# A change to a kernel

A Trainium2 kernel in raw Bass. Each change is traced through the code before it is run; then its result is given, and at the end why.

## The inputs

From the reference program:

~~~python
D_MODEL = 1024
BATCH = 1
SEQ = 256
DEPTH = 1
DEC_BATCH = 1
DEC_SEQ = 64
PAST_LEN = 128
CHUNK = 64
QBLOCK = 128
GLA_HEADS = 4
GLA_DK = D_MODEL // 8
GLA_DV = D_MODEL // 4
GLA_LOW_RANK = 16
GLA_TAU = 16.0
SB_HEADS = 16
SB_DH = D_MODEL // SB_HEADS
N_GROUPS = 4
EXPERTS_PER_GROUP = 8
N_EXPERTS = N_GROUPS * EXPERTS_PER_GROUP
TOP_K_IN_GROUP = 2
EXPERT_FF = D_MODEL // 2
DEEPNORM_ALPHA = (2.0 * DEPTH) ** 0.25
DEEPNORM_BETA = (8.0 * DEPTH) ** -0.25
LN_EPS = 1e-5
GLA_QK = GLA_HEADS * GLA_DK
GLA_V = GLA_HEADS * GLA_DV
SB_W = SB_HEADS * SB_DH
IN_SPLITS = (GLA_QK, GLA_QK, GLA_V, GLA_V, GLA_LOW_RANK, SB_W, SB_W, SB_W, D_MODEL, D_MODEL)
IN_WIDTH = sum(IN_SPLITS)
IN_OFFSETS = tuple(int(o) for o in np.cumsum(IN_SPLITS)[:-1])
kernel_name = "streaming_gla_stickbreak_hmoe"
~~~

The reference program's inputs, by name, type and shape:

~~~text
x_prompt: float32 [1, 256, 1024]
x_sample: float32 [1, 64, 1024]
cache_sb_k: float32 [1, 1, 128, 16, 64]
cache_sb_v: float32 [1, 1, 128, 16, 64]
state_gla: float32 [1, 1, 4, 128, 256]
c_prompt: float32 [1, 1024]
c_sample: float32 [1, 1024]
w_cond: float32 [1, 1024, 6144]
b_cond: float32 [1, 6144]
w_in: float32 [1, 1024, 8208]
w_gla_a2: float32 [1, 16, 512]
b_gla_a: float32 [1, 512]
gla_norm_g: float32 [1, 4, 256]
w_branch_a: float32 [1, 1024, 1024]
w_branch_b: float32 [1, 1024, 1024]
w_out: float32 [1, 1024, 1024]
ln1_g: float32 [1, 1024]
ln1_b: float32 [1, 1024]
w_group: float32 [1, 1024, 4]
b_group: float32 [1, 4]
w_router: float32 [1, 1024, 32]
b_router: float32 [1, 32]
w_exp_gate: float32 [1, 32, 1024, 512]
w_exp_up: float32 [1, 32, 1024, 512]
w_exp_down: float32 [1, 32, 512, 1024]
ln2_g: float32 [1, 1024]
ln2_b: float32 [1, 1024]
~~~

## The kernel

This version passes the check below. Parts that the changes do not touch are left out, as marked.

~~~python
from contextlib import ExitStack
import concourse.bass as bass
from concourse import mybir
F32 = mybir.dt.float32
F32R = mybir.dt.float32r
BF16 = mybir.dt.bfloat16
I32 = mybir.dt.int32
ALU = mybir.AluOpType
ACT = mybir.ActivationFunctionType
AXX = mybir.AxisListType.X
P = 128
D = 1024
KT = D // P
SEQ, DSEQ, PAST = 256, 64, 128
T = SEQ + DSEQ
TR = (128, 128, 64)
TC = (slice(0, 128), slice(128, 256), slice(256, 320))
GH, DK, DV = 4, 128, 256
# ... lines 19 to 21 left out
E = NG * EPG
# ... lines 23 to 28 left out
FAR = 1e4
SKIP = 100000
SLOTS = 64
OVER = (2 * T) // SLOTS
ROUNDS = -(-T // SLOTS) - 1
CB = 512
CW = KT * CB
DENSE_RING = 2
HI_SLOT, COND_SLOT = 2, 3
RING = 9
LAST_ORDER = (0, 2, 1)
LEVELS = 8
SLOT_TURNS = (0, 11, 22, 32, 43, 54)
OUT_SLOTS = (7, 8)
EXTRA_SLOT = RING
NORM_BANKS = ((3, 4), (5, 6), (3, 4))
# ... lines 45 to 47 left out
def projection_groups():
    groups, chunks, turns = [], [], []
    def chunk(matrix, col, slot=None):
# ... lines 51 to 53 left out
    def cond(c, slot=None):
# ... lines 55 to 61 left out
    def project(name, i, matrix, first, engine="act"):
# ... lines 63 to 73 left out
    for name, first, n in (("qa", 0, 4), ("ka", 512, 4), ("va", 1024, 8)):
# ... lines 75 to 77 left out
    for name, first in (("qb", 3088), ("kb", 4112), ("vb", 5136)):
# ... lines 79 to 82 left out
    for name, first in (("ga", 2048), ("gta", 6160), ("gtb", 7184)):
# ... lines 84 to 97 left out
GROUPS, DENSE = projection_groups()
ND = len(DENSE)
PROJ_BANKS = 3
PROJECTIONS = [n for n, g in enumerate(GROUPS) if g[0] not in EXTRA + ("lra", "out")]
def group_index(name, i):
    return [g[:2] for g in GROUPS].index((name, i))
def taken_count(upto, engine):
    return sum(g[2] == engine for g in GROUPS[:upto + 1])
def build(nc, a, out):
    ctx = ExitStack()
    with ctx:
        def sb(name, shape, dt=F32, stack=ctx):
            return stack.enter_context(nc.sbuf_tensor(name, shape, dt))
        def sem(name):
            return ctx.enter_context(nc.semaphore(name))
        ident = sb("ident", [P, P])
        ones = sb("ones", [P, P])
# ... lines 115 to 118 left out
        ident_b = sb("ident_b", [P, P], BF16)
        mask_sb = sb("mask_sb", [P, 512], BF16)
        slot_iota = sb("slot_iota", [P, 3 * SLOTS])
        e_iota = sb("e_iota", [P, 3, E])
# ... lines 123 to 129 stand in the diff
        silu_c = sb("silu_c", [P, KT, 32])
        mod = sb("mod", [P, 6 * KT, 2])
# ... lines 132 to 226 left out
        h2T = sb("h2T", [P, KT, T], F32, s3)
# ... lines 228 to 231 left out
        x1 = sb("x1", [P, 3, D])
# ... lines 233 to 235 left out
        ones_b = sb("ones_b", [P, P], BF16)
        tri_b = sb("tri_b", [P, P], BF16)
# ... lines 238 to 243 left out
        oh2 = sb("oh2", [P, 3, E])
        chosen = sb("chosen", [P, 3, E], BF16)
        pos = sb("pos", [P, 3, E])
        val = sb("val", [P, 3, E])
        rep = sb("rep", [P, 3, ROUNDS, E], BF16)
# ... lines 249 to 253 left out
        onehot = sb("onehot", [P, 3, 2 * SLOTS])
        pcol = sb("pcol", [P, 3])
        vcol = sb("vcol", [P, 3, 4])
# ... lines 257 to 261 left out
        xrow = [sb(f"xrow{i}", [P, CB]) for i in range(3)]
        xg = hf[:, 1, 0:CB].rearrange("p (q c s) -> p q c s", q=4, c=2)
        gs = hf[:, 0, 0:FF]
        xg_first = gf_rows[:, 0, 0:CB].rearrange("p (q c s) -> p q c s", q=4, c=2)
# ... lines 266 to 283 stand in the diff
            h_dve h_act h_pool hi_ready lo_ready lra_hi lra_lo h_moved ob_hi_ready ob_lo_ready cond_in
            proj_ready taken_act taken_dve xla_ps la_ready b_ps b_ready dec_ready exp_ready pd_ready lev_ps
            lev_taken lev_added kd_ready ke_ready ke_t ket_ready st_ps st_ready qe_ready go_ps go_ready ck_t
# ... lines 287 to 295 stand in the diff
        chunk_in = [sem(f"chunk_in{i}") for i in range(RING + 1)]
# ... lines 297 to 299 left out
            def add(self, ins):
                self.n += 1
                return ins.then_inc(self.s, 1)
            def done(self):
                self.eng.wait_ge(self.s, self.n)
# ... lines 305 to 307 left out
        def arrived(i):
            slot = DENSE[i][2]
# ... lines 310 to 312 left out
        def expert_use(s, turn):
            before = sum(c[2] == s for c in DENSE) if s != COND_SLOT else 0
# ... lines 315 to 323 left out
        def fin_bank(t, c):
            return bank[((0, 4), (2, 6), (7, 5))[t][c]][0:TR[t], :]
        block = ctx.enter_context(nc.Block())
        @block.sync
        def _(sp):
            def expert_chunk(e, q, slot):
                s = chunk_in[slot]
                dst = ring[slot]
# ... lines 332 to 342 left out
            def freed(i):
                before = [n for n in range(i) if DENSE[n][2] == DENSE[i][2]]
                if DENSE[i][2] == EXTRA_SLOT:
                    return freed(i - 1)
                if DENSE[i][2] in OUT_SLOTS:
                    return group_index("bb", KT - 1) + 1
# ... lines 349 to 355 stand in the diff
                    sp.wait_ge(*consumed(before[-1]))
# ... lines 357 to 368 stand in the diff
            sp.wait_ge(S["stored"], 32)
            expert_chunk(1, 0, 6)
            sp.wait_ge(*consumed(ND - 2))
            expert_chunk(0, 1, 1)
            expert_chunk(1, 1, 7)
            sp.wait_ge(*consumed(ND - 1))
# ... lines 375 to 410 left out
                sp.sem_inc(S["sp_passed"], 1)
# ... lines 412 to 425 left out
        def _(pool):
            ch = Chain(pool, S["pool_chain"])
            def select(t, pattern, base, cm, fill, op=ALU.is_ge):
                ch.done()
                ch.add(pool.affine_select(out=t, in_=t, compare_op=op, fill=fill, base=base, pattern=pattern,
                                          channel_multiplier=cm))
# ... lines 432 to 436 left out
            select(ident[:, :], [[-1, P]], 0, 1, 1.0, ALU.not_equal)
            ch.done()
# ... lines 439 to 445 stand in the diff
            select(neg_tri[:, :], [[-1, P]], 0, 1, 0.0)
            select(tri_strict[:, :], [[1, P]], -1, -1, 0.0)
            select(tri_tau[:, 0:P], [[1, P]], 0, -1, 0.0)
# ... lines 449 to 455 stand in the diff
                view = levels[:, n, :].rearrange("p (b c) -> p b c", c=size)
# ... lines 457 to 489 left out
            def rest(upto):
                while rests[0] < min(upto, len(PROJECTIONS)):
                    n = rests[0]
                    slot, c = DENSE[GROUPS[PROJECTIONS[n]][3]][2], slice((n % 4) * P, (n % 4 + 1) * P)
# ... lines 494 to 524 left out
            pool.dma_start(x1[:, 0:2, :], a["x_prompt"][0].rearrange("(t p) d -> p t d", p=P)).then_inc(S["x1_in"], 16)
            pool.dma_start(x1[0:64, 2, :], a["x_sample"][0]).then_inc(S["x1_in"], 16)
# ... lines 527 to 529 left out
            rest(PROJECTIONS.index(group_index("ba", 0)) + 4)
            pool.dma_start(b_route[:, 0:NG], a["b_group"][0].partition_broadcast(P)).then_inc(S["x1_in"], 16)
            pool.dma_start(b_route[:, NG:NG + E], a["b_router"][0].partition_broadcast(P)).then_inc(S["x1_in"], 16)
# ... lines 533 to 538 stand in the diff
                    pool.wait_ge(S["xg_t"], n - 2)
                if not isinstance(n, int):
# ... lines 541 to 576 left out
            pool.wait_ge(S["plan_ready"], 1)
# ... lines 578 to 582 left out
                pool.nop()
# ... lines 584 to 599 stand in the diff
                pool.wait_ge(S["normed_first"], c + 1)
                pool.tensor_tensor(x1[:, 0, h], x1[:, 0, h], ln2[:, 0, h], ALU.mult).then_inc(S["scaled_first"], 1)
                pool.wait_ge(S["scaled_first"], c + 1)
                pool.tensor_tensor(x1[:, 0, h], x1[:, 0, h], ln2[:, 1, h], ALU.add).then_inc(S["fin_ready0"], 1)
        @block.scalar
        def _(act):
# ... lines 606 to 616 left out
            def take(name, i):
# ... lines 618 to 638 left out
                elif name in ("vat", "vbt"):
                    dst = va if name == "vat" else vb
                    X.activation(dst[:, 0:2, i * P:i * P + P], src[:, 0:2 * P].rearrange("p (t d) -> p t d", t=2), ACT.Copy)
                    ins = X.activation(dst[0:64, 2, i * P:i * P + P], src[0:64, 2 * P:3 * P], ACT.Copy)
                else:
                    dst = {"ga": ga, "gta": gta, "gtb": gtb}[name]
# ... lines 645 to 664 left out
            def modulate(k):
                for g_, c in ((0, slice(0, SEQ)), (1, slice(SEQ, T))):
                    ch.add(X.activation(htmp[k][:, c], htmp[k][:, c], ACT.Identity, bias=mod[:, k, g_:g_ + 1],
                                        scale=mod[:, KT + k, g_:g_ + 1]))
# ... lines 669 to 776 left out
            first = PROJECTIONS.index(g[0])
# ... lines 778 to 800 left out
            for j in range(KT):
# ... lines 802 to 808 left out
                X.activation(m_hi[:, j, :], gta[:, j, :], ACT.Copy).then_inc(S["m_hi_ready"], 1)
            high_out(7)
            def modulated(t, c):
                g_, m = t // 2, TR[t]
                act.wait_ge(S["norm_t"], 2 * t + c + 1)
                for j in range(4):
                    k = 4 * c + j
                    last = X.activation(h2T[:, k, TC[t]], bank[NORM_BANKS[t][c]][:, j * P:j * P + m], ACT.Identity,
                                        bias=mod[:, 24 + k, g_:g_ + 1], scale=mod[:, 32 + k, g_:g_ + 1])
                last.then_inc(S["h2_act"], 1)
            def modulated_rows(n):
                t, c = divmod(n, 2)
                act.wait_ge(S["hb_t"], n + 1)
                dst = hf[0:TR[t], t, :].rearrange("r (b p q) -> r p b q", b=2, q=4)[:, 64 * c:64 * c + 64]
# ... lines 823 to 848 left out
            def silu(n, gs=gs):
                act.wait_ge(S["gu_ps"], n + 1)
# ... lines 851 to 864 stand in the diff
# ... lines 865 to 868 left out
            for e in range(3 + (E - 7) // 3 * 3, E - 1):
                silu(e)
                if e + 2 in slot_rows:
                    act.wait_ge(S["slots_ps"], e + 5 - E)
                    X.activation(slot_rows[e + 2], bank[7][:, 0:T], ACT.Copy).then_inc(S["slots_ready"], 1)
# ... lines 874 to 886 left out
            for i, t in enumerate(LAST_ORDER):
                act.wait_ge(S["nrm_sum"], 9 + i)
                deviation(t, 1)
                if i == 1:
                    act.wait_ge(S["shift_ready"], 1)
                    for c in range(2):
                        X.activation(x1[:, 0, c * CB:c * CB + CB], fin_bank(0, c), ACT.Identity, bias=shift[:, 0:1],
                                     scale=rstd[:, 0:1]).then_inc(S["normed_first"], 1)
            for t in (2, 0, 1):
                act.wait_ge(*((S["fin_ready"], LAST_ORDER.index(t)) if t else (S["fin_ready0"], 2)))
                dst = out["y_prompt"][0][t * P:t * P + P, :] if t < 2 else out["y_sample"][0]
# ... lines 898 to 900 left out
        def _(pe):
# ... lines 902 to 923 left out
            def idle_products(b, count):
                for _ in range(count):
                    mm(b[:, :], ident_b[:, :], mask_sb[:, :], start=True, stop=True)
# ... lines 927 to 1150 left out
            def turn_keys(n):
                t, c = divmod(n, 2)
                b = bank[5 + n % 3]
                if n >= 3:
                    pe.wait_ge(S["kb_tok"], n - 2)
                elif n == 0:
                    pe.wait_ge(S["w_ready"], SH)
# ... lines 1158 to 1170 stand in the diff
                feat(ob_hi, ob_lo, None if i else "ob_lo_ready")
# ... lines 1172 to 1179 stand in the diff
                    pe.wait_ge(S["oa_ready"], i - 1)
                else:
                    pe.wait_ge(S["o_taken"], KT)
                for t in range(3):
# ... lines 1184 to 1193 stand in the diff
                if n < 2:
# ... lines 1195 to 1229 left out
            pe.wait_ge(S["taken_dve"], taken_count(group_index("out", 5), "dve"))
# ... lines 1231 to 1234 left out
            turn_modulated(1)
# ... lines 1236 to 1242 stand in the diff
            for n in range(2, 6):
                turn_modulated(n)
            def first_rows():
                pe.wait_ge(S["hb_ready"], 6)
                pe.wait_ge(S["onehot_ready"], 1)
# ... lines 1248 to 1253 left out
            def index(n):
                pe.wait_ge(S["onehot_ready"], n + 1)
                pe.wait_ge(S["vcol_ready"], n + 1)
                if not isinstance(n, int) or n:
                    pe.wait_ge(S["sidx_ready"], n)
                if isinstance(n, int) and n in slot_rows:
                    if n == E - 1:
                        pe.wait_ge(S["slots_ready"], 1)
                    for t in range(3):
                        m = TR[t]
                        last = nc.tensor.transpose(bank[7][:, TC[t]], onehot[0:m, t, :], ident[0:m, 0:m])
                    last.then_inc(S["slots_ps"], 1)
                for t in range(3):
# ... lines 1267 to 1287 stand in the diff
                    pe.wait_ge(S["first_in"], 1)
                else:
                    pe.wait_ge(S[f"gathered{b}"], uses - 16 if b == 0 else uses)
                if not isinstance(n, int):
                    pe.sem_inc(S["pe_passed"], 1)
                quarters = xrow[b][:, :].rearrange("r (p q) -> r q p", q=4)
# ... lines 1294 to 1296 left out
            def gate_up(n, s, turn, xg=xg, ks=range(KT)):
                pe.wait_ge(S["xg_ready"], n + 1)
                pe.wait_ge(chunk_in[s], turn(s))
                pe.wait_ge(chunk_in[s + 1], turn(s + 1))
                for k in ks:
                    for q in range(2):
                        last = mm(bank[1][64 * q:64 * q + 64, :], xg[:, k % 4, k // 4, :],
                                  ring[s + q][:, k * FF:k * FF + FF], start=(k == 0), stop=(k == KT - 1),
                                  skip_group_check=True)
# ... lines 1306 to 1338 left out
            pe.wait_ge(S["flag_ready"], 1)
            mm(bank[4][:, 0:1], tri_strict[:, :], flags[:, 0:1], start=True, stop=True).then_inc(S["xr_ps"], 1)
            gate_up(0, 0, use_0, xg_first, range(KT // 2, KT))
            pe.wait_ge(S["pick_ready"], 1)
# ... lines 1343 to 1355 stand in the diff
            down(0, 0, use_0)
# ... lines 1357 to 1366 left out
            def add_rows(e, t, start, stop):
                pe.wait_ge(S["ys_ready"], e + 1)
                pe.wait_ge(S["slots_ready"], e + 3 - E)
                for c in range(2):
                    half = slice(64 * c, 64 * c + 64)
                    last = mm(fin_bank(t, c), slot_rows[e][half, TC[t]], ystage[e % 3][half, :], start=start, stop=stop,
                              skip_group_check=True)
                return last
# ... lines 1375 to 1378 left out
            with pe.If(n_over > 0):
# ... lines 1380 to 1385 left out
                    down(i + E, 0, use)
# ... lines 1387 to 1401 stand in the diff
            ch = Chain(dve, S["dve_chain"])
# ... lines 1403 to 1440 left out
                V.tensor_scalar(mod[:, 32:40, :], mod[:, 32:40, :], 1.0, None, ALU.add).then_inc(S["mod_ready"], 1)
# ... lines 1442 to 1450 left out
            for j in range(2):
# ... lines 1452 to 1457 left out
                first = KT + 4 * j
# ... lines 1459 to 1600 left out
                V.tensor_copy(kbtok[0:TR[t], t, c * 512:c * 512 + 512], bank[5 + n % 3][0:TR[t], :]).then_inc(S["kb_tok"], 1)
# ... lines 1602 to 1608 left out
            dve.wait_ge(S["taken_act"], taken_count(group_index("ct", 11), "act"))
            take_mod(16, 32)
            ch.add(V.tensor_copy(ones_b[:, :], ones[:, :]))
            ch.add(V.tensor_copy(tri_b[:, :], tri_strict[:, :]))
            ch.add(V.memset(lg[:, :, :], 0.0))
# ... lines 1614 to 1624 stand in the diff
                    .then_inc(S["oa_lo_ready"], 1)
            def out_rest(q):
                dve.wait_ge(S["wo_hi"], q + 1)
                raw, hi, lo = out_piece(q)
                V.tensor_tensor(lo, raw, hi.bitcast(F32), ALU.subtract).then_inc(S["wo_lo"], 1)
            def m_rest(j):
# ... lines 1631 to 1650 stand in the diff
                V.scalar_tensor_tensor(out=ga[:, j, :], in0=bank[3 + j % 2][:, 0:T], scalar=cols[:, 64 + j:65 + j],
                                       in1=ga[:, j, :], op0=ALU.mult, op1=ALU.mult).then_inc(S["oa_ready"], 1)
# ... lines 1653 to 1659 stand in the diff
                dve.wait_ge(S["proj_ready"], n + 1)
                ins = V.tensor_tensor(gta[:, j, :], bank[n % PROJ_BANKS][:, 0:T], gta[:, j, :], ALU.mult)
                ins.then_inc(S["taken_dve"], 1)
                dve.wait_ge(S["taken_dve"], KT + j + 1)
# ... lines 1664 to 1675 left out
                V.tensor_tensor(hf[0:m, t, h], bank[n % PROJ_BANKS][0:m, :], gm_rows[0:m, t // 2, h], ALU.mult)                    .then_inc(S["taken_dve"], 1)
# ... lines 1677 to 1692 left out
            def mixed(t, n):
# ... lines 1694 to 1696 left out
                tile_stats(3 + t, x1[0:TR[t], t, :], TR[t]).then_inc(S["nrm_sum"], 1)
            def normed(t, n):
                m = TR[t]
# ... lines 1700 to 1705 stand in the diff
# ... lines 1706 to 1716 left out
# ... lines 1717 to 1726 stand in the diff
            dve.wait_ge(S["lg_ready"], 2)
            def op(ins):
                ch.add(ins)
                ch.done()
            gl, el = lg[:, :, 0:NG], lg[:, :, NG:NG + E]
            def wide(col, n):
                return col.unsqueeze(2).to_broadcast([P, 3, n])
# ... lines 1734 to 1740 left out
            V.tensor_tensor(r4[0][:, :, :], gl, wide(r1[:, 0, :], NG), ALU.subtract).then_inc(S["ex_in"], 1)
            op(V.tensor_scalar(r4[2][:, :, :], r4[3][:, :, :], 1.0, -NEG, ALU.subtract, ALU.mult))
            selm, tmp32, oh1 = (r[:, :, :] for r in r32)
            for t in range(3):
                ch.add(V.tensor_tensor(r32[0][:, t, :].rearrange("p (g e) -> p g e", g=NG),
                                       lg[:, t, NG:NG + E].rearrange("p (g e) -> p g e", g=NG),
                                       r4[2][:, t, :].unsqueeze(2).to_broadcast([P, NG, EPG]), ALU.add))
            ch.done()
            first_max(selm, e_iota[:, :, :], E, r1[:, 1, :], tmp32, oh1)
# ... lines 1750 to 1772 stand in the diff
                else:
                    V.tensor_scalar(pcol[:, :], src, shift, None, ALU.subtract).then_inc(S["pcol_ready"], 1)
                dve.wait_ge(S["pcol_ready"], n + 1)
                for t in range(3):
                    last = V.tensor_scalar(onehot[:, t, :], slot_iota[:, SLOTS - turn:3 * SLOTS - turn], pcol[:, t:t + 1], None, ALU.is_equal)
                last.then_inc(S["onehot_ready"], 1)
            def indexed(n, r):
                dve.wait_ge(S["index_ps"], n + 1)
# ... lines 1781 to 1796 stand in the diff
            def gated(n, gs=gs):
                dve.wait_ge(S["gs_ready"], n + 1)
                V.tensor_tensor(gs[0:SLOTS, :], gs[SLOTS:P, :], bank[1][SLOTS:P, :], ALU.mult).then_inc(S["hrow_ready"], 1)
            def turned(n):
                dve.wait_ge(S["he_t"], n + 1)
                V.tensor_copy(he[:, :, :].rearrange("p f s -> p (f s)"), bank[6][:, 0:FT * SLOTS]).then_inc(S["he_ready"], 1)
            def step(n, r, b, before, ahead=True):
# ... lines 1804 to 1808 left out
# ... lines 1809 to 1815 stand in the diff
# ... lines 1816 to 1821 left out
            shares(0).then_inc(S["vcol_ready"], 1)
            op(V.tensor_copy(q_rep[:, :], q_iota[:, 1:2].to_broadcast([P, P])))
            for t in range(3):
                last = V.tensor_copy(rep[:, t, :, :], chosen[:, t, :].unsqueeze(1).to_broadcast([P, ROUNDS, E]))
            last.then_inc(S["rep_in"], 1)
            indexed(0, 0)
            dve.wait_ge(S["count_ps"], 1)
            V.tensor_tensor(flags[:, 0:1], bank[6][:, 0:1], q_iota[:, 1:2], ALU.is_gt).then_inc(S["flag_ready"], 1)
            gathered(0, xg_first)
            one_hots(1, 1, None, SLOT_TURNS[1])
            indexed(1, 1)
            dve.wait_ge(S["xr_ps"], 1)
            op(V.tensor_copy(flags[:, 1:2], bank[4][:, 0:1]))
            V.tensor_scalar(pick[:, :], x_iota[:, :], flags[:, 1:2], flags[:, 0:1], ALU.is_equal, ALU.mult)\
                .then_inc(S["pick_ready"], 1)
            dve.wait_ge(S["plan_ps"], 1)
# ... lines 1838 to 1840 left out
            V.tensor_copy(plan_i[0:1, 2 * OVER:2 * OVER + 1], bank[4][0:1, 128:129]).then_inc(S["plan_ready"], 1)
            one_hots(2, 2, None, SLOT_TURNS[2])
            gated(0, gs_first)
# ... lines 1844 to 1852 stand in the diff
            rows_out(0, 0, 0, None)
            step(1, 3, 1, None)
            step(2, 4, 2, None)
            with dve.Fori(0, (E - 3) // 6) as it:
                for r in range(3, 9):
# ... lines 1858 to 1869 stand in the diff
            with dve.If(n_over > 0):
                rows_out(E - 1, (E - 1) % 6, (E - 1) % 3, (E - 1) // 3)
                dve.wait_ge(S["scattered0"], 16 * USES[0])
                with dve.Fori(0, n_over) as i:
                    e = dve.value_load(plan_i[0:1, bass.ds(i, 1)], min_val=0, max_val=E - 1)
                    dve.wait_ge(S["scattered2"], i * 16 + 16 * USES[2])
                    one_hots(i + E, e, first_slot[:, bass.ds(i, 1)], 0)
                    indexed(i + E, 0)
                    gathered(i + E)
# ... lines 1879 to 1889 stand in the diff
                dve.wait_ge(S["fin_ps"], i + 1)
                for c in range(2):
                    ch.add(V.bn_stats(stats[0:m, t, 6 * c:6 * c + 6], fin_bank(t, c)))
                ch.done()
                V.bn_aggr(mv[0:m, t, :], stats[0:m, t, :]).then_inc(S["nrm_sum"], 1)
            def final_rows(i, t):
                m = TR[t]
                dve.wait_ge(S["nrm_sum"], 9 + i)
                for c in range(2):
                    h = slice(c * CB, c * CB + CB)
                    ch.add(V.scalar_tensor_tensor(out=x1[0:m, t, h], in0=fin_bank(t, c), scalar=mv[0:m, t, 0:1],
                                                  in1=ln2[0:m, 0, h], op0=ALU.subtract, op1=ALU.mult))
# ... lines 1902 to 1907 stand in the diff
            reciprocal(9, 0, 1)
            V.tensor_scalar(shift, mv[:, 0:1, 0], rstd[:, 0:1], -1.0, ALU.mult, ALU.mult).then_inc(S["shift_ready"], 1)
            dve.wait_ge(S["ln2_in"], 32)
# ... lines 1911 to 1935 left out
~~~

## The check

Each version is built for the chip and then run in the instruction-level simulator with its race detector on. The run must end, and the outputs must be finite and agree with the reference within bounds. A version can fail by a data race, a semaphore race, a deadlock, NaN or inf, wrong values, a read of memory that it has not written, or a refusal by the build. The simulator fills memory that was never written with NaN and refuses most reads of bytes that still belong to an earlier tile.

## Change 1, to the kernel above

~~~diff
--- before.py
+++ after.py
@@ -123,7 +123,6 @@
         g_iota = sb("g_iota", [P, 3, NG])
         tokval = sb("tokval", [P, 3])
         half_base = sb("half_base", [P, 1])
-        valid = sb("valid", [P, 3])
         q_iota = sb("q_iota", [P, 2])
         x_iota = sb("x_iota", [P, OVER])
         cols = sb("cols", [P, 72])
@@ -266,18 +265,18 @@
         gs_first = gf_rows[:, 0, CB:CB + FF]
         ystage = [sb(f"ystage{i}", [P, CB]) for i in range(3)]
         he = sb("he", [P, FT, SLOTS])
-        diag = ystage[1]
+        gate_cols = ystage[1]
         gate_slot = hf[:, 2, 0:512]
         slot_rows = {E - 2: hf[:, 1, CB:CB + T], E - 1: hf[:, 0, CB:CB + T]}
         zero_rows = gf_rows[:, 0, 0:CB]
         shift = mv[:, 8:9, 0]
         gate_base, gate_step = gf_rows[:, 1, 0:CB], gf_rows[:, 1, CB:2 * CB]
-        gate_diag = (ystage[0], ystage[1], ystage[2], gate_step)
         share_all = r32[0]
         gm_rows = gf_rows
         comb = [ring[3 + t // 2][:, (t % 2) * 2 * D:(t % 2 + 1) * 2 * D] for t in range(3)]
         ln2 = ring[5][:, 0:2 * D].rearrange("p (a d) -> p a d", a=2)
         ybuf = nc.dram_tensor("expert_rows", [4 * T, CB], F32, kind="Internal").ap()
+        gate_buf = nc.dram_tensor("gate_rows", [4, D], F32, kind="Internal").ap()
         hbuf = nc.dram_tensor("expert_inputs", [2 * T, CB], F32, kind="Internal").ap()
         bank = [ctx.enter_context(nc.psum_tensor(f"bank{i}", [P, 512], F32)) for i in range(8)]
         names = """const_ready rows_in x_in lra_in misc_in vecs_in x1_in cols_t silu_ready mod_ready xn_ready xn_t xt_ready
@@ -287,9 +286,9 @@
             ck_ready z_ready l_ready sp_ready rest_ready w_ready o_ready o_taken kb_t kb_tok on_ready on_t
             wo_hi wo_lo oa_ready oa_hi_ready oa_lo_ready sig_ready m_ready m_hi_ready m_lo_ready norm_ready
             norm_t hf_out gathered0 gathered1 gathered2 sidx_ready h2_dve h2_act lg_ps lg_ready ex_in ex_out rank_in rank_ps rep_in count_ps hb_t hb_ready
-            flag_ready xr_ps pick_ready plan_ps plan_ready gfr_in gfr_ps gf_ready onehot_ready
+            flag_ready xr_ps pick_ready plan_ps plan_ready gfr_ps gf_ready gates_stored attn_gate_in expert_gate_in onehot_ready
             first_ps first_in half_ps half_in xg_t xg_ready gu_ps gs_ready hrow_ready he_t he_ready down_ps ys_ready scattered0
-            scattered1 scattered2 index_ps gate_in gate_ps gate_copied gate_ready gate_chosen x1_scaled slots_ps slots_ready sp_passed ln2_in base_part base_ready0 base_ready normed_first scaled_first fin_ps comb_in0 comb_in1 comb_in2 vcol_ready
+            scattered1 scattered2 index_ps gate_ready gate_chosen x1_scaled slots_ps slots_ready sp_passed ln2_in base_part base_ready0 base_ready normed_first scaled_first fin_ps comb_in0 comb_in1 comb_in2 vcol_ready
             pcol_ready shift_ready fin_ready0 fin_ready stored act_chain dve_chain pool_chain gla_stored rstd_ready nrm_sum pe_passed
             pool_passed""".split()
         S = {n: sem(n) for n in names}
@@ -349,7 +348,9 @@
                 if DENSE[i][2] == COND_SLOT and len(before) == 1:
                     return group_index("ga", 0)
                 return consumed(before[-1])[1] if before else 0
-            for i in sorted(range(ND), key=freed):
+            def turn(i):
+                return freed(i) - (1.5 if DENSE[i][0] == "cond" and DENSE[i][2] == COND_SLOT else 0)
+            for i in sorted(range(ND), key=turn):
                 name, c0, slot = DENSE[i]
                 before = [n for n in range(i) if DENSE[n][2] == slot]
                 if before:
@@ -357,12 +358,19 @@
                 if slot == COND_SLOT and len(before) == 1:
                     sp.wait_ge(S["go_ps"], 6)
                     sp.wait_ge(S["st_ready"], 4)
+                if slot == OUT_SLOTS[0]:
+                    sp.wait_ge(S["gf_ready"], 1)
+                    sp.dma_start(gate_buf.rearrange("n (j c) -> j n c", c=P), gate_cols[0:KT, :].rearrange("j (n c) -> j n c", c=P))\
+                        .then_inc(S["gates_stored"], 16)
                 if slot in OUT_SLOTS:
                     sp.wait_ge(S["proj_ready"], group_index("bb", KT - 1) + 1)
                     sp.wait_ge(S["on_t"], KT)
                 src = SRC[name].rearrange("(k p) n -> p k n", p=P)[:, :, c0:c0 + CB]
                 dst = cond_slot if slot == COND_SLOT else ring[slot]
                 sp.dma_start(dst[:, :].rearrange("p (k n) -> p k n", k=KT), src).then_inc(arrived(i)[0], 16)
+            sp.wait_ge(S["gates_stored"], 16)
+            for g_ in range(2):
+                sp.dma_start(gm_rows[:, g_, :], gate_buf[g_, :].partition_broadcast(P)).then_inc(S["attn_gate_in"], 16)
             sp.wait_ge(S["proj_ready"], group_index("ba", KT - 1) + 1)
             expert_chunk(0, 0, 0)
             expert_chunk(2, 2, 5)
@@ -439,7 +447,7 @@
             pool.nop().then_inc(S["const_ready"], 1)
             for t, v in ((ones[:, :], 1.0), (neg_ones[:, :], -1.0),
                          (neg_tri[:, :], -1.0), (tri_strict[:, :], 1.0), (tri_tau[:, :], 1.0 / TAU),
-                         (ident_b[:, :], 0.0), (mask_sb[:, :], 0.0), (valid[:, :], 1.0),
+                         (ident_b[:, :], 0.0), (mask_sb[:, :], 0.0),
                          (levels[:, :, :], 1.0)):
                 ch.add(pool.memset(t, v))
             select(ident_b[:, :], [[-1, P]], 0, 1, 1.0, ALU.not_equal)
@@ -449,7 +457,6 @@
             for c in (0, 256):
                 select(mask_sb[:, c:c + P], [[1, P]], -1, -1, NEG)
             select(mask_sb[:, 448:512], [[1, 64]], -1, -1, NEG)
-            select(valid[:, 2:3], [[0, 1]], 63, -1, 0.0)
             select(levels[:, 0, :], [[-1, P]], 0, 1, 0.0, ALU.is_equal)
             for n in range(1, LEVELS):
                 size = 2 ** n
@@ -533,6 +540,11 @@
             rest(len(PROJECTIONS))
             pool.dma_start(ln1[:, 0, :], a["ln1_g"][0].partition_broadcast(P)).then_inc(S["vecs_in"], 16)
             pool.dma_start(ln1[:, 1, :], a["ln1_b"][0].partition_broadcast(P)).then_inc(S["vecs_in"], 16)
+            pool.wait_ge(S["taken_dve"], taken_count(group_index("out", 5), "dve"))
+            for c in range(2):
+                for g_, dst in enumerate((gate_base, gate_step)):
+                    pool.dma_start(dst[64 * c:64 * c + 64, :], gate_buf[2 + g_, c * CB:c * CB + CB].partition_broadcast(64))\
+                        .then_inc(S["expert_gate_in"], 16)
             def gather(n, r, b, before):
                 pool.wait_ge(S["sidx_ready"], n + 1)
                 if before:
@@ -584,16 +596,13 @@
             with pool.Else():
                 pool.nop()
             pool.wait_ge(S["gu_ps"], E - 2)
-            ch.add(pool.memset(comb[2][SLOTS:P, 0:D], 0.0))
+            pool.memset(comb[2][SLOTS:P, 0:D], 0.0).then_inc(S["base_ready"], 1)
+            pool.wait_ge(S["base_ready"], 1)
+            pool.wait_ge(S["x1_scaled"], 2)
+            pool.wait_ge(S["comb_in1"], 16)
+            ch.add(pool.tensor_tensor(comb[1][:, 0:D], comb[1][:, 0:D], comb[1][:, D:2 * D], ALU.add))
             ch.done()
-            pool.wait_ge(S["x1_scaled"], 3)
-            for t in LAST_ORDER[1:]:
-                m = TR[t]
-                pool.wait_ge(S[f"comb_in{t}"], 16)
-                ch.add(pool.tensor_tensor(comb[t][0:m, 0:D], comb[t][0:m, 0:D], comb[t][0:m, D:2 * D], ALU.add))
-                ch.done()
-                pool.tensor_tensor(comb[t][0:m, 0:D], comb[t][0:m, 0:D], x1[0:m, t, :], ALU.add)\
-                    .then_inc(S["base_ready"], 1)
+            pool.tensor_tensor(comb[1][:, 0:D], comb[1][:, 0:D], x1[:, 1, :], ALU.add).then_inc(S["base_ready"], 1)
             pool.wait_ge(S["ln2_in"], 32)
             for c in range(2):
                 h = slice(c * CB, c * CB + CB)
@@ -851,14 +860,6 @@
                 X.activation(gs[SLOTS:P, :], bank[1][0:SLOTS, :], ACT.Silu).then_inc(S["gs_ready"], 1)
             act.wait_ge(S["first_ps"], 1)
             X.activation(xrow[0][:, :], bank[2][:, :], ACT.Copy).then_inc(S["first_in"], 1)
-            for n in range(4):
-                g_, c = divmod(n, 2)
-                for i in range(4):
-                    last = X.activation(gate_diag[n][:, i * P:i * P + P], ident[:, :], ACT.Copy,
-                                        scale=mod[:, 40 + 4 * c + i, g_:g_ + 1])
-                last.then_inc(S["gate_in"], 1)
-            act.wait_ge(S["gate_ps"], 1)
-            X.activation(gate_base, bank[0][:, :], ACT.Copy).then_inc(S["gate_copied"], 1)
             silu(0, gs_first)
             act.wait_ge(S["hf_out"], 48)
             for e in range(1, 3):
@@ -1158,13 +1159,13 @@
                 for j in range(4):
                     last = nc.tensor.transpose(b[0:TR[t], j * P:j * P + P], kb[:, 4 * c + j, TC[t]], ident[:, :])
                 last.then_inc(S["kb_t"], 1)
-            def gate_rows(n):
-                pe.wait_ge(S["gfr_in"], n + 1)
-                if n == 0:
-                    pe.wait_ge(S["kb_tok"], 6)
-                else:
-                    pe.wait_ge(S["gf_ready"], n)
-                mm(bank[5][:, :], ones[:, :], diag[:, :], start=True, stop=True).then_inc(S["gfr_ps"], 1)
+            def gate_turn():
+                pe.wait_ge(S["mod_ready"], 3)
+                pe.wait_ge(S["kb_tok"], 6)
+                for n in range(4):
+                    first = (16, 40)[n // 2]
+                    last = nc.tensor.transpose(bank[5][0:KT, n * P:n * P + P], mod[:, first:first + KT, n % 2], ident[:, :])
+                last.then_inc(S["gfr_ps"], 1)
             for n in range(3):
                 turn_keys(n)
             for i in range(KT):
@@ -1172,8 +1173,8 @@
                 if i == 0:
                     for n in range(3, 6):
                         turn_keys(n)
-                if i in (2, 4, 6):
-                    gate_rows(i // 2 - 1)
+                if i == 2:
+                    gate_turn()
                 if i == 0:
                     pe.wait_ge(S["on_ready"], 1)
                 if i >= 2:
@@ -1184,10 +1185,9 @@
                     n = TR[t]
                     last = nc.tensor.transpose(bank[3 + i % 2][:, TC[t]], on[0:n, t, i * P:i * P + P], ident[0:n, 0:n])
                 last.then_inc(S["on_t"], 1)
-            gate_rows(3)
             for i in range(KT):
                 feat(oa_hi, oa_lo, None if i else "oa_lo_ready")
-            pe.wait_ge(S["gf_ready"], 4)
+            pe.wait_ge(S["gf_ready"], 1)
             for n in range(6):
                 t, c = divmod(n, 2)
                 b = free_bank()[0:TR[t], :]
@@ -1236,7 +1236,7 @@
             pe.wait_ge(S["h2_act"], 4)
             logits(1)
             turn_norm(2)
-            idle_products(bank[1], 6)
+            idle_products(bank[1], 3)
             pe.wait_ge(S["h2_dve"], 1)
             pe.wait_ge(S["h2_act"], 5)
             logits(2)
@@ -1267,21 +1267,21 @@
                     m = TR[t]
                     last = mm(bank[5][:, 0:4], onehot[0:m, t, :], vcol[0:m, t, :], start=(t == 0), stop=(t == 2))
                 last.then_inc(S["index_ps"], 1)
-            idle_products(bank[3], 16)
+            idle_products(bank[3], 9)
             pe.wait_ge(S["rank_in"], 1)
             for t in range(3):
                 r = bank[1][:, E * t:E * t + E]
                 for u in range(t):
                     mm(r, ones_b[:, :], chosen[:, u, :], start=(u == 0), stop=False)
-                last = mm(r, tri_b[:, :], chosen[:, t, :], start=(t == 0), stop=True)
+                last = mm(r, tri_b[0:TR[t], :], chosen[0:TR[t], t, :], start=(t == 0), stop=True)
             last.then_inc(S["rank_ps"], 1)
             idle_products(bank[3], 4)
             first_rows()
             index(0)
             pe.wait_ge(S["rep_in"], 1)
             for t in range(3):
-                last = mm(bank[6][:, 0:1], rep[:, t, :, :].rearrange("p j e -> p (j e)"),
-                          ones_b[:, 0:1], start=(t == 0), stop=(t == 2))
+                last = mm(bank[6][:, 0:1], rep[0:TR[t], t, :, :].rearrange("p j e -> p (j e)"),
+                          ones_b[0:TR[t], 0:1], start=(t == 0), stop=(t == 2))
             last.then_inc(S["count_ps"], 1)
             def turn_rows(n, b, uses):
                 if isinstance(n, int) and n == 0:
@@ -1343,13 +1343,6 @@
             mm(bank[4][:, 64:64 + OVER], q_rep[:, :], pick[:, :], start=True, stop=True)
             mm(bank[4][0:1, 96:96 + OVER], q_iota[:, 0:1], pick[:, :], start=True, stop=True)
             mm(bank[4][0:1, 128:129], flags[:, 0:1], ones[:, 0:1], start=True, stop=True).then_inc(S["plan_ps"], 1)
-            pe.wait_ge(S["lg_ready"], 2)
-            for g_ in range(2):
-                pe.wait_ge(S["gate_in"], 2 * g_ + 2)
-                for c in range(2):
-                    last = mm(bank[7 * g_][64 * c:64 * c + 64, :], ones[:, 0:64], gate_diag[2 * g_ + c][:, :], start=True,
-                              stop=True, skip_group_check=True)
-                last.then_inc(S["gate_ps"], 1)
             index(2)
             turn_hidden(0, gs_first)
             turn_rows(1, 1, 16)
@@ -1387,15 +1380,22 @@
                 pe.nop()
             with pe.Else():
                 pe.nop()
-            for t in LAST_ORDER:
-                m = TR[t]
-                if t:
-                    add_rows(E - 2, t, True, False)
-                pe.wait_ge(*((S["base_ready"], LAST_ORDER.index(t)) if t else (S["base_ready0"], 1)))
+            def add_base(t, stop):
+                pe.wait_ge(S["base_ready0" if t != 1 else "base_ready"], (1, 2, 2)[t])
+                if t == 2:
+                    pe.wait_ge(S["base_ready"], 1)
                 for c in range(2):
-                    mm(fin_bank(t, c), ident[:, 0:m], comb[t][:, c * CB:c * CB + CB], start=False, stop=False,
-                       skip_group_check=True)
-                add_rows(E - 1, t, False, True).then_inc(S["fin_ps"], 1)
+                    last = mm(fin_bank(t, c), ident[:, 0:TR[t]], comb[t][:, c * CB:c * CB + CB], start=False, stop=stop,
+                              skip_group_check=True)
+                return last
+            add_rows(E - 2, 2, True, False)
+            add_base(0, False)
+            add_rows(E - 1, 0, False, True).then_inc(S["fin_ps"], 1)
+            add_rows(E - 1, 2, False, False)
+            add_base(2, True).then_inc(S["fin_ps"], 1)
+            add_rows(E - 2, 1, True, False)
+            add_rows(E - 1, 1, False, False)
+            add_base(1, True).then_inc(S["fin_ps"], 1)
         @block.vector
         def _(dve):
             V = nc.vector
@@ -1614,11 +1614,6 @@
             ch.add(V.memset(vcol[:, :, 3], 0.0))
             ch.done()
             ch.add(V.memset(vcol[:, 2, 3:4], 1.0))
-            def diagonals(n):
-                g_, c = divmod(n, 2)
-                V.tensor_tensor(diag[:, :].rearrange("p (j i) -> p j i", j=4), ident[:, :].unsqueeze(1).to_broadcast([P, 4, P]),
-                                mod[:, 16 + 4 * c:20 + 4 * c, g_].unsqueeze(2).to_broadcast([P, 4, P]), ALU.mult)\
-                    .then_inc(S["gfr_in"], 1)
             def oa_rest(j):
                 dve.wait_ge(S["oa_hi_ready"], j + 1)
                 V.tensor_tensor(oa_lo[:, j, :], ga[:, j, :], oa_hi[:, j, :].bitcast(F32), ALU.subtract)\
@@ -1631,20 +1626,15 @@
                 dve.wait_ge(S["m_hi_ready"], j + 1)
                 V.tensor_tensor(m_lo[:, j, :], gta[:, j, :], m_hi[:, j, :].bitcast(F32), ALU.subtract)\
                     .then_inc(S["m_lo_ready"], 1)
-            def take_gate_rows(n):
-                g_, c = divmod(n, 2)
-                dve.wait_ge(S["gfr_ps"], n + 1)
-                V.tensor_copy(gm_rows[:, g_, c * 512:c * 512 + 512], bank[5][:, :]).then_inc(S["gf_ready"], 1)
-            diagonals(0)
             dve.wait_ge(S["sig_ready"], 1)
             g0 = group_index("bb", 0)
             for j in range(KT):
                 n = g0 + j
                 dve.wait_ge(S["proj_ready"], n + 1)
                 V.tensor_tensor(gtb[:, j, :], bank[n % PROJ_BANKS][:, 0:T], gtb[:, j, :], ALU.mult).then_inc(S["taken_dve"], 1)
-                if j in (3, 5, 7):
-                    take_gate_rows((j - 3) // 2)
-                    diagonals((j - 1) // 2)
+                if j == 3:
+                    dve.wait_ge(S["gfr_ps"], 1)
+                    V.tensor_copy(gate_cols[0:KT, :], bank[5][0:KT, :]).then_inc(S["gf_ready"], 1)
                 if j == 0:
                     dve.wait_ge(S["sig_ready"], 2)
                 dve.wait_ge(S["on_t"], j + 1)
@@ -1653,7 +1643,6 @@
                 if j:
                     oa_rest(j - 1)
             oa_rest(KT - 1)
-            take_gate_rows(3)
             dve.wait_ge(S["sig_ready"], 3)
             for j in range(KT):
                 n = g0 + KT + j
@@ -1700,6 +1689,7 @@
                 reciprocal(n, 3 + t, 1)
                 V.tensor_scalar(x2n[0:m, t, :], x1[0:m, t, :], mv[0:m, 3 + t, 0:1], rstd[0:m, 3 + t:4 + t],
                                 ALU.subtract, ALU.mult).then_inc(S["norm_ready"], 1)
+            dve.wait_ge(S["attn_gate_in"], 32)
             residual(0, 0)
             residual(0, 1)
             dve.wait_ge(S["vecs_in"], 32)
@@ -1717,10 +1707,10 @@
             V.tensor_tensor(lg[:, 0:2, :], bank[0][:, 0:80].rearrange("p (t n) -> p t n", t=2)[:, :, 0:NG + E],
                             b_route[:, :].unsqueeze(1).to_broadcast([P, 2, NG + E]), ALU.add).then_inc(S["lg_ready"], 1)
             dve.wait_ge(S["norm_t"], 5)
-            for k in range(4):
-                last = V.tensor_scalar(h2T[:, k, TC[2]], bank[NORM_BANKS[2][0]][:, k * P:k * P + TR[2]],
-                                       mod[:, 32 + k, 1:2], mod[:, 24 + k, 1:2], ALU.mult, ALU.add)
-            last.then_inc(S["h2_dve"], 1)
+            ch.add(V.tensor_tensor(h2T[:, 0:4, TC[2]], bank[NORM_BANKS[2][0]][:, :].rearrange("p (k n) -> p k n", k=4)[:, :, 0:TR[2]],
+                                   mod[:, 32:36, 1].unsqueeze(2).to_broadcast([P, 4, TR[2]]), ALU.mult))
+            ch.done()
+            V.tensor_tensor(h2T[:, 0:4, TC[2]], h2T[:, 0:4, TC[2]], mod[:, 24:28, 1].unsqueeze(2).to_broadcast([P, 4, TR[2]]), ALU.add)                .then_inc(S["h2_dve"], 1)
             dve.wait_ge(S["lg_ps"], 3)
             V.tensor_tensor(lg[0:DSEQ, 2, :], bank[0][0:DSEQ, 80:80 + NG + E], b_route[0:DSEQ, :], ALU.add)\
                 .then_inc(S["lg_ready"], 1)
@@ -1750,23 +1740,26 @@
             op(V.scalar_tensor_tensor(out=selm, in0=oh1, scalar=2 * NEG, in1=selm, op0=ALU.mult, op1=ALU.add))
             first_max(selm, e_iota[:, :, :], E, r1[:, 2, :], tmp32, oh2[:, :, :])
             V.tensor_tensor(r1[:, 4, :], r1[:, 2, :], r1[:, 1, :], ALU.subtract).then_inc(S["ex_in"], 1)
-            op(V.tensor_tensor(chosen[:, :, :], oh1, oh2[:, :, :], ALU.add))
-            V.tensor_tensor(chosen[:, :, :], chosen[:, :, :], wide(valid[:, :], E), ALU.mult).then_inc(S["rank_in"], 1)
+            V.tensor_tensor(chosen[:, :, :], oh1, oh2[:, :, :], ALU.add).then_inc(S["rank_in"], 1)
             dve.wait_ge(S["rank_in"], 1)
             op(V.tensor_scalar(vcol[:, :, 1], tokval[:, :], 0.5, -SKIP / 2, ALU.mult, ALU.add))
             op(V.tensor_tensor(val[:, :, :], oh2[:, :, :], wide(tokval[:, :], E), ALU.add))
             dve.wait_ge(S["rank_ps"], 1)
-            op(V.scalar_tensor_tensor(out=pos[:, :, :], in0=chosen[:, :, :], scalar=-FAR,
-                                      in1=bank[1][:, 0:3 * E].rearrange("p (t e) -> p t e", t=3), op0=ALU.mult, op1=ALU.add))
+            ranks = bank[1][:, 0:3 * E].rearrange("p (t e) -> p t e", t=3)
+            V.scalar_tensor_tensor(out=pcol[:, :], in0=chosen[:, :, 0], scalar=-FAR, in1=ranks[:, :, 0], op0=ALU.mult,
+                                   op1=ALU.add).then_inc(S["pcol_ready"], 1)
+            dve.wait_ge(S["pcol_ready"], 1)
+            for t in range(3):
+                last = V.tensor_scalar(onehot[:, t, :], slot_iota[:, SLOTS:3 * SLOTS], pcol[:, t:t + 1], None, ALU.is_equal)
+            last.then_inc(S["onehot_ready"], 1)
+            V.tensor_copy(vcol[:, :, 0], val[:, :, 0])
+            op(V.scalar_tensor_tensor(out=pos[:, :, :], in0=chosen[:, :, :], scalar=-FAR, in1=ranks, op0=ALU.mult, op1=ALU.add))
             def shares(e):
                 return V.tensor_copy(vcol[:, :, 2], share_all[:, :, bass.ds(e, 1)].rearrange("p t e -> p (t e)"))
             def one_hots(n, e, shift, turn):
-                if not isinstance(n, int) or n:
-                    dve.wait_ge(S["index_ps"], n)
-                last = V.tensor_copy(vcol[:, :, 0], val[:, :, bass.ds(e, 1)].rearrange("p t e -> p (t e)"))
-                if not isinstance(n, int) or n:
-                    last = shares(e)
-                    last.then_inc(S["vcol_ready"], 1)
+                dve.wait_ge(S["index_ps"], n)
+                V.tensor_copy(vcol[:, :, 0], val[:, :, bass.ds(e, 1)].rearrange("p t e -> p (t e)"))
+                shares(e).then_inc(S["vcol_ready"], 1)
                 src = pos[:, :, bass.ds(e, 1)].rearrange("p t e -> p (t e)")
                 if shift is None:
                     V.tensor_copy(pcol[:, :], src).then_inc(S["pcol_ready"], 1)
@@ -1781,16 +1774,20 @@
                 V.tensor_copy(share[r][:, :], bank[5][:, 2:4])
                 V.tensor_scalar(sidx[r][:, :], bank[5][:, 0:2], 2.0, half_base[:, 0:1], ALU.mult, ALU.add)\
                     .then_inc(S["sidx_ready"], 1)
-            def rows_out(n, r, b, before):
+            def choose_gate(n, r):
                 dve.wait_ge(S["sidx_ready"], n + 1)
                 V.scalar_tensor_tensor(out=gate_slot, in0=gate_step, scalar=share[r][:, 1:2], in1=gate_base, op0=ALU.mult,
                                        op1=ALU.add).then_inc(S["gate_chosen"], 1)
+            def weigh_rows(n, r, b, before):
                 dve.wait_ge(S["gate_chosen"], n + 1)
                 dve.wait_ge(S["down_ps"], n + 1)
                 if before is not None:
                     dve.wait_ge(S[f"scattered{b}"], before * 16)
                 V.scalar_tensor_tensor(out=ystage[b][:, :], in0=bank[3][:, :], scalar=share[r][:, 0:1], in1=gate_slot,
                                        op0=ALU.mult, op1=ALU.mult).then_inc(S["ys_ready"], 1)
+            def rows_out(n, r, b, before):
+                choose_gate(n, r)
+                weigh_rows(n, r, b, before)
             def gathered(n, xg=xg):
                 dve.wait_ge(S["xg_t"], n + 1)
                 V.tensor_copy(xg[:, :, :, :].rearrange("p q c s -> p (q c s)"), bank[2][:, :]).then_inc(S["xg_ready"], 1)
@@ -1809,7 +1806,6 @@
                 turned(n)
                 gathered(n + 1)
                 rows_out(n, (r + 4) % 6, b, before)
-            one_hots(0, 0, None, SLOT_TURNS[0])
             dve.wait_ge(S["ex_out"], 2)
             op(V.tensor_reduce(r1[:, 6, :], r4[1][:, :, :], AXX, ALU.add))
             op(V.tensor_scalar(r1[:, 7, :], r1[:, 5, :], 1.0, None, ALU.add))
@@ -1844,9 +1840,8 @@
             indexed(2, 2)
             turned(0)
             gathered(1)
-            dve.wait_ge(S["gate_copied"], 1)
-            dve.wait_ge(S["gate_ps"], 2)
-            V.tensor_tensor(gate_step, bank[7][:, :], gate_base, ALU.subtract).then_inc(S["gate_ready"], 1)
+            dve.wait_ge(S["expert_gate_in"], 64)
+            V.tensor_tensor(gate_step, gate_step, gate_base, ALU.subtract).then_inc(S["gate_ready"], 1)
             dve.wait_ge(S["gate_ready"], 1)
             dve.wait_ge(S["hf_out"], 48)
             dve.wait_ge(S["first_ps"], 1)
@@ -1858,12 +1853,13 @@
                     step(it * 6 + r, (r + 2) % 6, r % 3, it * 2 + r // 3)
             for e in range(3 + (E - 3) // 6 * 6, E - 1):
                 step(e, (e + 2) % 6, e % 3, e // 3, e < E - 2)
-            def rebase_first():
-                dve.wait_ge(S["x1_scaled"], 1)
-                dve.wait_ge(S["comb_in0"], 16)
-                V.tensor_tensor(comb[0][:, 0:D], comb[0][:, 0:D], comb[0][:, D:2 * D], ALU.add).then_inc(S["base_part"], 1)
-                dve.wait_ge(S["base_part"], 1)
-                V.tensor_tensor(comb[0][:, 0:D], comb[0][:, 0:D], x1[:, 0, :], ALU.add).then_inc(S["base_ready0"], 1)
+            def rebase(i, t):
+                m = TR[t]
+                dve.wait_ge(S["x1_scaled"], t + 1)
+                dve.wait_ge(S[f"comb_in{t}"], 16)
+                V.tensor_tensor(comb[t][0:m, 0:D], comb[t][0:m, 0:D], comb[t][0:m, D:2 * D], ALU.add).then_inc(S["base_part"], 1)
+                dve.wait_ge(S["base_part"], i + 1)
+                V.tensor_tensor(comb[t][0:m, 0:D], comb[t][0:m, 0:D], x1[0:m, t, :], ALU.add).then_inc(S["base_ready0"], 1)
             n_over = dve.value_load(plan_i[0:1, 2 * OVER:2 * OVER + 1], min_val=0, max_val=OVER)
             gated(E - 1)
             turned(E - 1)
@@ -1879,11 +1875,12 @@
                     gated(i + E)
                     turned(i + E)
                     rows_out(i + E, 0, 2, i + USES[2])
-                rebase_first()
+                rebase(0, 0)
                 dve.nop()
             with dve.Else():
-                rebase_first()
-                rows_out(E - 1, (E - 1) % 6, (E - 1) % 3, (E - 1) // 3)
+                choose_gate(E - 1, (E - 1) % 6)
+                rebase(0, 0)
+                weigh_rows(E - 1, (E - 1) % 6, (E - 1) % 3, (E - 1) // 3)
                 dve.nop()
             def final_stats(i, t):
                 m = TR[t]
@@ -1902,6 +1899,7 @@
                 reciprocal(9 + i, t, 1)
                 V.scalar_tensor_tensor(out=x1[0:m, t, :], in0=x1[0:m, t, :], scalar=rstd[0:m, t:t + 1], in1=ln2[0:m, 1, :],
                                        op0=ALU.mult, op1=ALU.add).then_inc(S["fin_ready"], 1)
+            rebase(1, 2)
             final_stats(0, 0)
             final_stats(1, 2)
             dve.wait_ge(S["nrm_sum"], 9)
~~~

### Trace

1. Hunks in diff order.
- `valid` is removed (allocation, memset, select).
- `diag` becomes `gate_cols = ystage[1]`. `gate_diag` goes and DRAM `gate_buf` [4, 1024] is added.
- Semaphores `gfr_in gate_in gate_ps gate_copied` go; `gates_stored attn_gate_in expert_gate_in` come.
- SP: sort key `turn`, a store of `gate_cols`, two broadcasts into `gm_rows`.
- Pool: four broadcasts into `gate_base`/`gate_step`; the tail adds only tile 1 and zeroes half of `comb[2]`.
- ACT: the `gate_diag` block goes.
- PE: `gate_turn` on bank 5, fewer idle products, partial-K rank and count matmuls, the gate matmuls on banks 0 and 7 go, the final accumulation is reordered.
- DVE: one gate copy, waits for gates, broadcast form of the h2T tile, inlined one-hot for expert 0, split `rows_out`, `rebase` for tiles 0 and 2.

2. Do removed `valid` rows still leak? Removed mask: `chosen[64:128, 2, :]` now holds one-hots. The rank matmul reads `chosen[0:TR[t], t, :]` with `tri_b[0:TR[t], :]`, so K=64 for t=2, output 128x32. The inner `u` loop reaches only 0 and 1, whose rows are full. The count uses `rep[0:TR[t], ...]` and `ones_b[0:TR[t], 0:1]`; ROUNDS is 4, so 4*32=128 output rows. `index` uses `onehot[0:m]` and `vcol[0:m]`, and so do the transposes. Garbage in `pos` rows 64-127 of tile 2 reaches none of the printed matmuls.

3. Gate layout. `gate_turn` transposes `mod[:, first:first+8, n%2]`, [128, 8], into `bank[5][0:8, n*128...]`, n=0,1 with first=16, n=2,3 with first=40. DVE copies [8, 512] to `gate_cols`. The store writes `gate_buf[n, j*128+c]`, j being the row, which is `mod[c, first+j, n%2]`. Old `gm_rows[:, g_, c*512...]` held column block 16+4c..., the same order. Four fp32 transposes share bank 5, and none accumulates, so clearing bits does no harm.

4. Is `mod` complete for that read? `pe.wait_ge(S["mod_ready"], 3)` is the guard. The printed increment is on `mod[:, 32:40, :]`; the calls giving the total are left out, except that `take_mod(16, 32)` stands before the DVE loop. DVE has issued it before the `gfr_ps` wait, so a count of 3 reached there cannot block. The total itself is not visible.

5. Bank 5 hazards. `turn_keys` reads finish by `kb_tok` 6, waited by `gate_turn` at i=2, after keys 3 to 5 issued at i=0. DVE reads bank 5 at j=3 after `gfr_ps` 1, and PE waits `gf_ready` 1 before the output groups. PE i=3 needs `oa_ready` 2, from DVE j=1, so DVE j=3 can be fed. No cycle.

6. Can SP deadlock on `gf_ready`? It waits there just before the out chunk in slot 7, where it already waits for `proj_ready` of bb 7. PE reaches `gate_turn` at i=2, earlier than that. Slot 7 can only carry the out chunk, since an earlier use would wait for bb 7 and block. Thus one store, `gates_stored` 16.

7. The new sort subtracts 1.5 for conditional chunks in the cond slot. The second one moves from ga 0 to ga 0 minus 1.5 and waits `go_ps` 6, `st_ready` 4. Could it hold a chunk needed before `go_ps` 6? Only chunks with `freed` equal to ga0-1 are overtaken; they replace chunks used up to that point, and the ring places their own use later. The order inside the cond slot stays monotone. The placement of `go_ps` in PE is left out, so this closes on the ring depth and not fully.

8. `gm_rows` writes. SP waits `gates_stored` 16 and issues two DMAs; DVE waits `attn_gate_in` 32, the full total, before `residual(0, 0)`. Old DVE writes of the same rows started at j=3; the SP write follows `gf_ready`, bb 7 and `on_t` KT. SP reaches these DMAs before any expert chunk wait, so DVE is not starved. `ystage[1]` is rewritten by DVE far after that, ordered through `gates_stored`.

9. Pool's four DMAs overwrite row 1 of the same buffer after `taken_dve` through out 5, when every residual has read it. DRAM visibility passes gates_stored, attn_gate_in, DVE, taken_dve. Values: `dst[64c:64c+64] <- gate_buf[2+g_, c*CB...]`, matching old rows 64c. DVE waits 64 = 4*16, then subtracts in place. The Trainium skill's DMA page says only a full count means that all data landed; both totals are full.

10. Removed PE `lg_ready` 2 wait and bank 0/7 writes: who else leaned on them? The next printed writer of bank 0 is the final sum, long after `rank_in`, which DVE issues after both logit reads. ACT `gate_base` and `gate_copied` waits go together. No orphaned wait is printed.

11. h2T tile 2: one PSUM input [P,4,64] times `mod[:,32:36,1]`, chain wait, then plus `mod[:,24:28,1]`. Same scale and shift, legal operands.

12. Inlined one-hot: turn 0 gives `SLOTS:3*SLOTS`. `pcol_ready` is 1, and `one_hots(1)` waits 2. New risk: `pos` reads bank 1 after `onehot_ready` 1. May PE overwrite bank 1? `index(0)` waits `vcol_ready` 1, which DVE posts after the chained `pos` op, and the printed `gate_up(0)` calls come after it. Part of `first_rows` is left out; its printed result is bank 2. Later calls give n=1 and up, so the dropped conditionals match.

13. Tail counts. `base_ready`: memset 1, tile 1 gives 2. `base_ready0`: tile 0 gives 1, tile 2 gives 2. `add_base(2)` waits both (2 and 1), so the zero half and the real half of `comb[2]` are ready; `add_base(1)` waits 2. `base_part`: 1 in either branch, then 2. In Else DVE does `choose_gate`, `rebase(0, 0)`, `weigh_rows`; PE's base of tile 0 no longer needs ys 32. `fin_ps` order stays 0, 2, 1.

14. `add_rows(E - 2, 2, True, False)` now writes banks 7 and 5 earlier, waiting only `slots_ready` 1. Is ACT's copy of bank 7 for E-1 ordered? ACT does it after `silu(E-3)` and before `silu(E-2)`; the skill's PSUM page gives ScalarE a strict FIFO queue, and PE has consumed the hidden rows of later experts, produced behind those silus. Bank 5 is read by DVE `indexed` ahead of `turned`, whose `he_ready` the down product needs. Banks 2 and 6 follow ys 32. Each bank of tiles 1 and 2 gets one start first; tile 0's start lies in left-out lines, as the old loop also assumed.

15. Is `x1_scaled` counted in tile order? Pool waits 2 for tile 1, DVE waits t+1. Old code waited 1 for tile 0 and 3 for all. The producer is left out; order 0, 1, 2 would make all correct, and nothing printed contradicts it.

16. No printed line fails. The riskiest new access is the tile-2 partial sum in banks 7 and 5, closed by ACT order and the he chain; next are the unseen totals of `mod_ready` and `x1_scaled`. The forecast is a pass.

Verdict before the run: it passes the check (chance of passing: 82 in 100).

### Result

The version passed the check. It also gave the right result on a Trainium2 chip.

## Why change 1 passed

A near version failed with a data race:

~~~text
PsumBankConflict: PSUM bank conflict (core 0): DVE READ(bank4) and the earlier Activation READ(bank4) both use PSUM bank 4, partitions 0-31, and nothing orders them: the earlier instruction is Activation instruction #389 and engine DVE is only synchronized with Activation instructions through #384.
Prior Instruction I-1684 : ACT Activation out=[dt.float32@h2T_set+2496:[[2560, 128], [1, 64]]] in=[dt.float32@bank4_set+384:[[512, 128], [1, 64]], dt.float32@mod_set+63:[[96, 128], [1, 1]], dt.float32@mod_set+79:[[96, 128], [1, 1]], 0] func=ActivationFunctionType.Identity  update:S[h2_act]++1
[cut]
~~~

From that version to this one (the hunks that bear on the fault; 4 others are left out):

~~~diff
--- before.py
+++ after.py
@@ -820,5 +821,5 @@
                 g_, m = t // 2, TR[t]
                 act.wait_ge(S["norm_t"], 2 * t + c + 1)
-                for j in range(2 if t == 2 else 0, 4):
+                for j in range(4):
                     k = 4 * c + j
                     last = X.activation(h2T[:, k, TC[t]], bank[NORM_BANKS[t][c]][:, j * P:j * P + m], ACT.Identity,
@@ -1710,10 +1711,5 @@
                                    mod[:, 32:36, 1].unsqueeze(2).to_broadcast([P, 4, TR[2]]), ALU.mult))
             ch.done()
-            V.tensor_tensor(h2T[:, 0:4, TC[2]], h2T[:, 0:4, TC[2]], mod[:, 24:28, 1].unsqueeze(2).to_broadcast([P, 4, TR[2]]), ALU.add)
-            dve.wait_ge(S["norm_t"], 6)
-            for k in range(4, 6):
-                last = V.tensor_scalar(h2T[:, k, TC[2]], bank[NORM_BANKS[2][1]][:, (k - 4) * P:(k - 4) * P + TR[2]],
-                                       mod[:, 32 + k, 1:2], mod[:, 24 + k, 1:2], ALU.mult, ALU.add)
-            last.then_inc(S["h2_dve"], 1)
+            V.tensor_tensor(h2T[:, 0:4, TC[2]], h2T[:, 0:4, TC[2]], mod[:, 24:28, 1].unsqueeze(2).to_broadcast([P, 4, TR[2]]), ALU.add)                .then_inc(S["h2_dve"], 1)
             dve.wait_ge(S["lg_ps"], 3)
             V.tensor_tensor(lg[0:DSEQ, 2, :], bank[0][0:DSEQ, 80:80 + NG + E], b_route[0:DSEQ, :], ALU.add)\
~~~

The place most easily broken is the tile-2 part of `h2T`, which the change rewrites for the Vector engine while the Scalar engine fills another part. `NORM_BANKS[2]` is (3, 4). The Vector engine now reads only `bank[NORM_BANKS[2][0]]`, bank 3, for k 0 to 3. The Scalar engine's `for j in range(4)` covers k 4 to 7 from bank 4, so each engine has a bank of its own.

The near version split bank 4. The Scalar engine took j 2 and 3, and the Vector engine took k 4 and 5, waiting only `norm_t` 6, which orders it behind TensorE but not behind the Scalar engine. The message's prior instruction, I-1684, reads bank 4 at +384 with `mod` offsets 63 and 79. Those are k 7, group 1, so j 3. The Vector instruction is cut from the message; likely it is one of those k 4 and 5 reads.

The rule that decides it comes from the message and from the Trainium skill's PSUM page: two engines on one bank and quadrant need an order, even when both only read and their columns differ. The Vector engine's later printed read of bank 4 waits `xr_ps`, which TensorE posts after its wait on `h2_act` 5.

The trace in hindsight. The forecast was right, but no step decided this risk: step 11 checked values and operands and never asked which bank the Scalar engine reads.

Step 7, "Only chunks with `freed` equal to ga0-1 are overtaken": false, since the second chunk of the cond slot overtakes none: no chunk has `freed` equal to ga0-1, and none with a lower index has `freed` equal to ga0. Step 13, "no longer needs ys 32": false, since the old loop also issued tile 0's base before `add_rows(E - 1, ...)`. Step 14, "waiting only `slots_ready` 1": false, since `add_rows(E - 2, ...)` also waits `ys_ready` 31.

Steps 4, 7, 14 and 15 rested partly on left-out lines. The pass settles those doubts for the run: the `mod_ready` total, the SP order, tile 0's start and the `x1_scaled` order.

To carry over. When a change divides a normalised tile between the Vector and Scalar engines, list the PSUM bank each one reads. A shared bank and quadrant needs an order between the two engines, such as a wait, directly or through a third engine, even for reads of disjoint columns.
